# A change to a kernel

A Trainium2 kernel in raw Bass. Each change is traced through the code before it is run; then its result is given, and at the end why.

## The inputs

From the reference program:

~~~python
D_MODEL = 1024
BATCH = 1
SEQ = 256
DEPTH = 2
SSD_HEADS = 16
SSD_HEAD_DIM = 64
SSD_INNER = SSD_HEADS * SSD_HEAD_DIM
SSD_GROUPS = 2
SSD_STATE = 128
SSD_CONV = 4
SSD_CHUNK = 128
SSD_CONV_CH = SSD_INNER + 2 * SSD_GROUPS * SSD_STATE
DT_MIN = 1e-3
DT_MAX = 1e-1
SGU_WIDTH = 1024
SGU_GROUPS = 8
SGU_GROUP_DIM = SGU_WIDTH // SGU_GROUPS
SGU_CHUNK = 128
MLA_HEADS = 16
MLA_Q_RANK = 256
MLA_KV_RANK = 128
MLA_NOPE = 64
MLA_ROPE = 32
MLA_V = 64
MLA_QK = MLA_NOPE + MLA_ROPE
MLA_WIDTH = MLA_HEADS * MLA_V
ATTN_BLOCK = 128
ROPE_BASE = 10000.0
N_BRANCH = 3
IN_SSD = 2 * SSD_INNER + 2 * SSD_GROUPS * SSD_STATE + SSD_HEADS
IN_SGU = 2 * SGU_WIDTH
IN_MLA = MLA_Q_RANK + MLA_KV_RANK + MLA_ROPE
IN_GATE = N_BRANCH * D_MODEL
N_IN = IN_SSD + IN_SGU + IN_MLA + IN_GATE
FFN_DENSE = 2816
N_EXPERTS = 8
TOP_K = 2
FFN_EXPERT = 3584
N_DENSE = (DEPTH + 1) // 2
N_MOE = DEPTH // 2
EPS = 1e-6
LN_EPS = 1e-5
kernel_name = 'hybrid_ssd_sgu_mla_moe_block'
~~~

The reference program's inputs, by name, type and shape:

~~~text
x: float32 [1, 256, 1024]
mix_norm_g: float32 [2, 1024]
w_in: float32 [2, 1024, 8112]
conv_w: float32 [2, 4, 1536]
conv_b: float32 [2, 1536]
dt_bias: float32 [2, 16]
a_log: float32 [2, 16]
d_skip: float32 [2, 16]
ssd_norm_g: float32 [2, 1024]
sgu_ln_g: float32 [2, 1024]
sgu_ln_b: float32 [2, 1024]
sgu_w: float32 [2, 8, 128, 128]
sgu_b: float32 [2, 8, 128]
q_norm_g: float32 [2, 256]
w_uq: float32 [2, 256, 1536]
kv_norm_g: float32 [2, 128]
w_ukv: float32 [2, 128, 2048]
q_head_g: float32 [2, 96]
k_head_g: float32 [2, 96]
w_br_ssd: float32 [2, 1024, 1024]
w_br_sgu: float32 [2, 1024, 1024]
w_br_mla: float32 [2, 1024, 1024]
w_out: float32 [2, 1024, 1024]
ffn_norm_g: float32 [2, 1024]
ffn_w_gate: float32 [1, 1024, 2816]
ffn_w_up: float32 [1, 1024, 2816]
ffn_w_down: float32 [1, 2816, 1024]
router_w: float32 [1, 1024, 8]
moe_w_gate: float32 [1, 8, 1024, 3584]
moe_w_up: float32 [1, 8, 1024, 3584]
moe_w_down: float32 [1, 8, 3584, 1024]
~~~

## The kernel

This version passes the check below. Parts that the changes do not touch are left out, as marked.

~~~python
from contextlib import ExitStack
import concourse.bass as bass
from concourse import mybir
ALU = mybir.AluOpType
ACT = mybir.ActivationFunctionType
F32 = mybir.dt.float32
I32 = mybir.dt.int32
F32R = mybir.dt.float32r
AX = mybir.AxisListType
P = 128
NT = 2
D = 1024
KD = D // P
DEPTH = 2
HEADS = 16
HD = 64
QK = 96
NOPE = 64
HALF_ROPE = 16
CONV_CHUNKS = 12
TAPS = 4
EPS = 1e-6
LN_EPS = 1e-5
SCALE = QK ** -0.5
N = 512
SLOT = KD * N
FFN_DENSE = 2816
FFN_EXPERT = 3584
EXPERTS = 8
MAX_ITEMS = 11
ITEM_SLOTS = 16
C_Z, C_XBC, C_DT, C_U, C_V, C_LAT, C_GATE = 0, 1024, 2560, 2576, 3600, 4624, 5040
LAT = 416
ROWS = {}
# ... lines 35 to 37 left out
    ROWS[_name] = _at
    _at += _n
N_ROWS = _at
CONST = {}
# ... lines 42 to 46 left out
N_CONST = _at
# ... lines 48 to 60 left out
def psum_jobs():
    j = ["vec"] + [f"ht{t}{h}" for t in range(NT) for h in range(2)]
    j += [f"xbc{i}" for i in range(6)] + ["dt"] + ["lat0", "lat1"]
    j += ["u00", "u01"]
    j += ["cs"] + [f"xt{t}{h}" for t in range(NT) for h in range(2)] + ["bt", "cb", "latT0", "latT1"]
    j += [f"q{t}{n}" for t in range(NT) for n in range(3)]
    j += [f"kv{t}{n}" for t in range(NT) for n in range(4)]
    j += ["u10", "u11"]
    j += ["st0", "st1", "yo0", "yo1"] + [f"rb0{q}" for q in range(4)]
    j += ["v00", "v01", "yd00", "yd01"] + [f"rb1{q}" for q in range(4)]
    j += ["v10", "v11", "yd10", "yd11"] + [f"z{n}{t}" for n in range(2) for t in range(NT)] + ["wt0", "wt1"]
    j += [x for i in range(3) for x in closing_part("ssd", i)] + ["lng0", "lng1", "lnb0", "lnb1"]
    j += [x for i in range(3, 5) for x in closing_part("ssd", i)]
    j += [f"qT{t}{i}" for t in range(NT) for i in range(4)]
    j += [f"mx{t}{h}" for t in range(NT) for h in range(2)] + closing_part("sgu", 0)
    j += [f"kT{t}{i}" for t in range(NT) for i in range(4)]
    for kind, i in attention_order():
        if kind == "close":
            j += closing_part("sgu", i)
        else:
            j += [f"{kind}{i}"]
    j += closing("mla")
    j += [f"mT{t}{h}" for h in range(2) for t in range(NT)]
    j += [f"out{n}{t}" for n in range(2) for t in range(NT)]
    j += [f"ft{t}{h}" for t in range(NT) for h in range(2)]
    return j
def closing_part(br, i):
    if i == 1:
        return [f"yT_{br}{t}{h}" for t in range(NT) for h in range(2)]
    what, n = (("gate", 0), None, ("br", 0), ("gate", 1), ("br", 1))[i]
    return [f"{what}_{br}{n}{t}" for t in range(NT)]
def closing(br):
    return [x for i in range(5) for x in closing_part(br, i)]
GROUPS = [(0, 4 * q, 4) for q in range(4)] + [(1, 2 * q, 2) for q in range(8)]
def attention_order():
    out = []
    for s in range(len(GROUPS) + 2):
        if s < len(GROUPS):
            out.append(("sc", s))
        if s in (1, 3, 5, 7):
            out.append(("close", (s + 1) // 2))
        if 1 <= s <= len(GROUPS):
            out.append(("pt", s - 1))
        if s >= 2:
            out.append(("o", s - 2))
    return out
PANELS = mixer_panels()
JOBS = psum_jobs()
JOB = {name: i for i, name in enumerate(JOBS)}
assert len(JOB) == len(JOBS)
RING = 3
MOE_RING = 7
DENSE_PANELS = [(c, min(N, FFN_DENSE - c)) for c in range(0, FFN_DENSE, N)]
MOE_PANELS = [(c, N) for c in range(0, FFN_EXPERT, N)]
LAYER_USES = len(PANELS) + 3 * len(DENSE_PANELS)
LAYER_FILLS = [len(range(s, LAYER_USES, RING)) for s in range(RING)]
assert 3 * len(MOE_PANELS) % MOE_RING == 0
ITEM_USES = 3 * len(MOE_PANELS) // MOE_RING
MIXER_HI_SLOTS = 4
MIXER_AHEAD = 3
HI_SLOTS = 6
AHEAD = 4
WHOLE = ("uq", "ukv")
MIXER_PIECES = [(use, r) for use, panel in enumerate(PANELS) if panel[0] not in WHOLE for r in range(4)]
# ... lines 125 to 148 left out
NEEDED, USED = pieces_needed()
# ... lines 150 to 166 left out
    def through(self, kind, i):
        return self.first[self.at[(kind, i)] + 1]
DENSE = Split([w for _, w in DENSE_PANELS])
MOE = Split([w for _, w in MOE_PANELS])
EARLY = 4
assert len(MOE.pieces) % HI_SLOTS == 0 and EARLY <= MOE.first[1]
SCATTER_BANKS = (6, 7, 1, 3)
class Chain:
    def __init__(self, eng, sem):
        self.eng, self.sem, self.n = eng, sem, 0
    def mark(self, ins):
        self.n += 1
        ins.then_inc(self.sem, 1)
    def sync(self):
        self.eng.wait_ge(self.sem, self.n)
    def link(self, ins):
        self.mark(ins)
        self.sync()
def hybrid_trunk(nc, A, out):
    with ExitStack() as ctx:
        def sb(name, shape, dt=F32):
            return ctx.enter_context(nc.sbuf_tensor(name, shape, dt))
# ... lines 189 to 192 left out
        vec = sb("vec", [P, P])
# ... lines 194 to 199 left out
        small = sb("small", [P, 512])
# ... lines 201 to 207 left out
        ps = ctx.enter_context(nc.psum_tensor("ps", [P, 8, N], F32))
        n_pieces = [0]
        def piece(at, *shape):
            n = 1
            for s in shape:
                n *= s
            assert at + n <= free, (at, n, free)
            n_pieces[0] += 1
            v = nc.alloc_sbuf_tensor_at(f"piece{n_pieces[0]}", [P] + list(shape), F32, offset=arena_base + 4 * at)[:]
            return v, at + -(-n // 8) * 8
# ... lines 218 to 241 left out
        vs, at = piece(at, NT, D)
# ... lines 243 to 245 left out
        yT, at = piece(at, KD, NT * P)
# ... lines 247 to 268 left out
        def over(name, base, at, shape):
            return nc.alloc_sbuf_tensor_at(name, [P] + shape, F32R, offset=base + 4 * at)
# ... lines 271 to 288 left out
        def tiny(n):
            s_at[0] += n
            assert s_at[0] <= 512
            return small[:, s_at[0] - n:s_at[0]]
        def by(ap, **kw):
            (n1, s1), = [(a, b) for a, b in kw.items()]
            return ap.rearrange(f"p (a {n1}) -> p a {n1}", **{n1: s1})
# ... lines 296 to 316 left out
        mv = by(tiny(4), h=2)
        lrs = tiny(2)
        lss = tiny(2)
        def cst(name, n):
            return const[:, CONST[name]:CONST[name] + n]
        ident = cst("ident", P)
        tri = cst("tri", P)
        before = cst("before", P)
# ... lines 325 to 328 left out
        def col(name, i, n=1):
            return cols[:, ROWS[name] + i:ROWS[name] + i + n]
        def spread(ap, n):
            return ap.unsqueeze(2).to_broadcast([ap.shape[0], ap.shape[1], n])
        def repeat(ap, n):
            return ap.unsqueeze(1).to_broadcast([ap.shape[0], n, ap.shape[1]])
        def sem(name):
            return ctx.enter_context(nc.semaphore(name))
# ... lines 337 to 344 left out
        vec_used = sem("vec_used")
# ... lines 346 to 351 left out
        def local(name):
            s = sem(name)
            numbers.append(s.num)
            return s
        bank_full = local("bank_full")
# ... lines 357 to 360 left out
        S = {name: local(name) for name in (
# ... lines 362 to 369 left out
            "picked", "gathered", "xg_made", "xg_hi_made", "xg_lo_made", "wpickT_full", "wpickT_made", "y_copied", "scattered", "added", "zeroed",
            "logits", "chosen", "ranks", "gap_made", "gap_exp",
            "zeros_made")}
        assert numbers == list(range(numbers[0], numbers[0] + len(numbers)))
        cleared = range(numbers[0], numbers[-1] + 1)
        bank_uses = [len(JOBS[b::8]) for b in range(8)]
        splitters = {}
        def keep_ahead(eng, name):
            if id(eng) in splitters and JOB[name] >= JOB["xbc0"]:
                splitters[id(eng)](NEEDED[name] + (MIXER_AHEAD if NEEDED[name] != NEEDED["q00"] or JOB[name] > JOB["q00"]
                                                   else 0))
        def norm_pieces(i, step):
            return min(NEEDED["yT_ssd11"] + 4 * i + step + 4, NEEDED["br_ssd11"] + MIXER_AHEAD)
        def piece_free(eng, c):
            if c >= MIXER_HI_SLOTS:
                what, n = USED[c - MIXER_HI_SLOTS]
                if what == "job":
                    eng.wait_ge(bank_full, JOB[n] + 1)
                else:
                    eng.wait_ge(S["mixer_piece_used"], n)
        def mixer_piece(c):
            use, r = MIXER_PIECES[c]
            name, src, _, width = PANELS[use]
            sl = use % RING
            def cut(ap):
                ap = ap[:, 0:KD * width].rearrange("p (k n) -> p k n", k=KD)
                return ap[:, :, r * P:(r + 1) * P] if name.startswith("xbc") else ap[:, 2 * r:2 * r + 2, :]
            kc, n = (KD, P) if name.startswith("xbc") else (2, width)
            hi = mixer_hi[:, c % MIXER_HI_SLOTS, 0:kc * n].rearrange("p (k n) -> p k n", k=kc)
            return sl, cut(slots[sl]), hi, cut(w_lo[sl])
        def take(eng, name):
            keep_ahead(eng, name)
            eng.wait_ge(bank_full, JOB[name] + 1)
            return ps[:, JOB[name] % 8]
        def give(name, ins):
            ins.then_inc(bank_free[JOB[name] % 8], 1)
        def given(eng, name):
            keep_ahead(eng, name)
            eng.wait_ge(bank_free[JOB[name] % 8], JOB[name] // 8 + 1)
        def wait_panel(eng, split, kind, i):
            eng.wait_ge(S["panel_done"], split.at[(kind, i)] + 1)
        def split_pieces(eng, split, done_, upto, slot_of, one_piece, wait_full):
            while done_[0] < min(upto, len(split.pieces)):
                c = done_[0]
                u, at_, n, last = split.pieces[c]
                wait_full(c, u, at_ == 0)
                one_piece(w_hi[:, c % HI_SLOTS, 0:n], slot_of(u), at_, n)
                done_[0] += 1
        def hidden_in(i, tiles):
            return slice(0, 2) if tiles == 2 else slice(i % 2, i % 2 + 1)
        def hidden_free(eng, split, i, tiles):
            if i > 2 - tiles:
                wait_panel(eng, split, "down", i - (1 if tiles == 2 else 2))
        def turned_before(split, i, tiles):
            if i == 0 or (tiles == 1 and i == len(split.widths) - 1):
                return split.through("up", i)
            return split.through("down", i - 1)
        def hi_free(eng, split, c):
            if c >= HI_SLOTS:
                u, _, _, last = split.pieces[c - HI_SLOTS]
                if last:
                    eng.wait_ge(S["panel_done"], u + 1)
                else:
                    eng.wait_ge(S["piece_used"], c - HI_SLOTS + 1 - u)
        def halves(name):
            return sorted(((t, hh) for t in range(NT) for hh in range(2)), key=lambda x: JOB[f"{name}{x[0]}{x[1]}"])
        def begin(eng, turn):
            eng.wait_ge(go, turn)
            eng.sem_inc(begun, 1)
        def rows(w):
            return w.rearrange("l (k p) n -> l p k n", p=P)
        W = {"in": rows(A["w_in"]), "uq": rows(A["w_uq"]), "ukv": rows(A["w_ukv"]), "ssd": rows(A["w_br_ssd"]),
             "sgu": rows(A["w_br_sgu"]), "mla": rows(A["w_br_mla"]), "out": rows(A["w_out"])}
        chunks_of = {"uq": 2, "ukv": 1}
        def slot_view(s, kchunks, width):
            return slots[s][:, 0:kchunks * width].rearrange("p (k n) -> p k n", k=kchunks)
        uses0 = [LAYER_FILLS[s] + len(range(s, len(PANELS), RING)) for s in range(RING)] + [0] * (MOE_RING - RING)
        def dense_slot(u):
            return (len(PANELS) + u) % RING
        def moe_slot(u):
            return u % MOE_RING
        block = ctx.enter_context(nc.Block())
        @block.sync
        def _(sp):
# ... lines 454 to 456 left out
            with sp.Fori(0, DEPTH) as L:
                one = bass.ds(L, 1)
                def panel(use):
                    name, src, c, width = PANELS[use]
                    s, n = use % RING, use // RING
                    kc = chunks_of.get(src, KD)
                    sp.wait_ge(ring_used[s], L * LAYER_FILLS[s] + n + 1)
                    if c == 0:
                        sp.sem_inc(fills_begun, 1)
                    sp.dma_start(slot_view(s, kc, width),
                                 W[src][one, :, :, c:c + width].rearrange("a p k n -> p (a k) n")
                                 ).then_inc(ring_full[s], 16)
                sp.wait_ge(vec_used, L + 1)
                sp.sem_inc(fills_begun, 1)
                for name, src, n in (("mix", "mix_norm_g", 8), ("ffn", "ffn_norm_g", 8), ("conv_b", "conv_b", 12),
# ... lines 472 to 482 left out
                for i, src in enumerate(("dt_bias", "a_log", "d_skip")):
                    sp.dma_start(heads_b[:, i, :], A[src][one, :].to_broadcast([P, HEADS])).then_inc(small_in, 16)
                for i, src in enumerate(("q_head_g", "k_head_g")):
                    sp.dma_start(gain_b[:, i, :], A[src][one, :].to_broadcast([P, QK])).then_inc(small_in, 16)
                with nc.allow_non_contiguous_dma(reason="sixteen columns of each row"):
                    sp.dma_start(w_dt[:], W["in"][one, :, :, C_DT:C_DT + HEADS].rearrange("a p k n -> p (a k) n")
# ... lines 489 to 506 left out
            def moe_panel(item, u, expert):
                kind, p = MOE.order[u]
                c, width = MOE_PANELS[p]
                s, n = u % MOE_RING, u // MOE_RING
                sp.wait_ge(ring_used[s], item * ITEM_USES + (uses0[s] + n + 1))
                if kind == "down":
                    dst = slots[s].rearrange("p (k n) -> p k n", n=D)
                    w = moe_w[kind][expert, :, c // P:c // P + 4, :]
                else:
                    dst = slot_view(s, KD, width)
                    w = moe_w[kind][expert, :, :, c:c + width]
                sp.dma_start(dst, w.rearrange("a p k n -> p (a k) n")).then_inc(ring_full[s], 16)
# ... lines 519 to 538 left out
        def _(pool):
            pool.memset(vec[:], 0.0).then_inc(setup_done, 1)
            pool.memset(xin[:, :, :, 0:TAPS - 1], 0.0).then_inc(setup_done, 1)
            pool.memset(ones[:], 1.0).then_inc(setup_done, 1)
            pool.memset(small[:], 0.0).then_inc(setup_done, 1)
            pool.wait_ge(setup_done, 4)
            for s in range(MOE_RING):
# ... lines 546 to 563 left out
        def _(pe):
            turn = [0]
            unreleased = []
            def bank(name):
                i = turn[0]
                assert JOBS[i] == name, (JOBS[i], name)
                turn[0] += 1
                if i >= 8:
                    pe.wait_ge(bank_free[i % 8], i // 8)
                return ps[:, i % 8]
            def done(ins):
                ins.then_inc(bank_full, 1)
            def release():
                while unreleased:
                    s, signal, n = unreleased.pop(0)
                    pe.wait_ge(signal, n)
                    pe.sem_inc(ring_used[s], 1)
            def turn_over(name, parts):
                b = bank(name)
                at = 0
                for a in parts:
                    n, m = a.shape[0], a.shape[1]
                    last = pe.transpose(b[0:m, at:at + n], a, ident[0:n, 0:n])
                    at += n
                done(last)
            def htile(kk, t):
                return hT[:, kk, t * P:(t + 1) * P]
            def both(a_hi, a_lo):
                return lambda kk, t: (a_hi[:, kk, t * P:(t + 1) * P], a_lo[:, kk, t * P:(t + 1) * P])
            hsplit, ssplit, ysplit = both(hT_hi, hT_lo), both(ssd_hi, yT_lo), both(yT_hi, yT_lo)
            def ffn(split, tiles, slot_of, lhs, acc, before_turn=None, before_down=None, early=0):
                n_panels = len(split.widths)
                def turn_hidden(i):
                    pe.wait_ge(S["h_made"], i + 1)
                    for t in range(tiles):
                        for j in range(split.widths[i] // P):
                            last = pe.transpose(ps[:, 2 + t, j * P:(j + 1) * P], h[:, t, j * P:(j + 1) * P], ident)
                    last.then_inc(S["t_full"], 1)
                for c, (u, at_, n, ends) in enumerate(split.pieces):
# ... lines 603 to 611 left out
                    for t in range(tiles):
# ... lines 613 to 621 left out
                        else:
                            b = ps[:, (0 if kind == "gate" else 2) + t, 0:width]
                            for j in range(n // width):
# ... lines 625 to 629 left out
                                last = pe.matmul(b, a_lo, hi[:, cs_], start=False, stop=(kk == KD - 1))
                    last.then_inc(S["panel_done" if ends else "piece_used"], 1)
                    if at_ == 0:
                        release()
# ... lines 634 to 647 left out
            with pe.Fori(0, DEPTH) as L:
                turn[0] = 0
                use = [0]
                def panel(name):
                    assert PANELS[use[0]][0] == name, (PANELS[use[0]], name)
                    s, n = use[0] % RING, use[0] // RING
                    src, width = PANELS[use[0]][1], PANELS[use[0]][3]
                    use[0] += 1
                    if name in WHOLE:
                        pe.wait_ge(ring_full[s], L * (16 * LAYER_FILLS[s]) + 16 * (n + 1))
                    return s, slot_view(s, chunks_of.get(src, KD), width), width
                piece_no = [0]
                def split_piece():
                    c = piece_no[0]
                    piece_no[0] += 1
                    pe.wait_ge(S["mixer_lo_made"], c + 1)
                    return mixer_piece(c)[2:]
                def project(name, lhs):
                    s, _, width = panel(name)
                    banks = [bank(f"{name}{t}") for t in range(NT)]
                    for r in range(4):
                        hi, lo = split_piece()
                        for t in range(NT):
                            b = banks[t][:, 0:width]
                            for j in range(2):
                                kk = 2 * r + j
                                a_hi, a_lo = lhs(kk, t)
                                pe.matmul(b, a_hi, hi[:, j, :], start=(kk == 0), stop=False)
                                pe.matmul(b, a_hi, lo[:, j, :], start=False, stop=False)
                                last = pe.matmul(b, a_lo, hi[:, j, :], start=False, stop=(kk == KD - 1))
                            if r == 3:
                                done(last)
                        if r < 3:
                            last.then_inc(S["mixer_piece_used"], 1)
                        if r == 0:
                            release()
                    unreleased.append((s, bank_full, turn[0]))
                def close_part(br, i, y, ready):
                    if i == 1:
                        for t in range(NT):
                            ready(t)
                            for hh in range(2):
                                turn_over(f"yT_{br}{t}{hh}",
                                          [y[:, t, c * P:(c + 1) * P] for c in range(4 * hh, 4 * hh + 4)])
                        return
                    what, n = (("gate", 0), None, ("br", 0), ("gate", 1), ("br", 1))[i]
                    if i == 2:
                        pe.wait_ge(S["yT_lo_made"], 4 * ("ssd", "sgu", "mla").index(br) + 4)
                    project(f"{what}_{br}{n}", hsplit if what == "gate" else ssplit if br == "ssd" else ysplit)
                begin(pe, L + 1)
# ... lines 698 to 783 left out
                for c in range(NT):
# ... lines 785 to 793 left out
                    for g in range(2):
                        pe.wait_ge(S["mt_made"], 4 * c + 2 * g + 2)
                        b = bank(f"yd{c}{g}")
                        for i in range(8):
                            hh = 8 * g + i
                            last = pe.matmul(b[:, i * HD:(i + 1) * HD], mt[:, hh // 4, (hh % 4) * P:(hh % 4 + 1) * P],
                                             xs[:, c, hh * HD:(hh + 1) * HD], start=True, stop=True)
                        done(last)
                project("z0", hsplit)
                project("z1", hsplit)
                def norm_vectors():
                    for what, row in (("lng", "ln_g"), ("lnb", "ln_b")):
                        for hh in range(2):
                            b = bank(f"{what}{hh}")
                            for i in range(4):
                                r = ROWS[row] + 4 * hh + i
                                last = pe.matmul(b[:, i * P:(i + 1) * P], ident[:, r:r + 1].to_broadcast([P, P]), vec[:, :],
                                                 start=True, stop=True)
                            done(last)
                    pe.wait_ge(bank_full, turn[0])
                    pe.sem_inc(vec_used, 1)
                for i in range(2):
                    turn_over(f"wt{i}", [sgu_raw[:, g, :] for g in range(4 * i, 4 * i + 4)])
                for i in range(5):
                    close_part("ssd", i, xh, lambda t: pe.wait_ge(S["y_normed"], t + 1))
                    if i == 2:
                        release()
                        norm_vectors()
                def turn_heads(w_no, name, src):
                    for t in range(NT):
                        pe.wait_ge(S["hnorm_made"], 2 * w_no + t + 1)
                        for i in range(4):
                            turn_over(f"{name}{t}{i}",
                                      [src[:, t, hh * QK:(hh + 1) * QK] for hh in range(4 * i, 4 * i + 4)])
                def u_ready(t):
                    given(pe, f"mx{t}0")
                    given(pe, f"mx{t}1")
                turn_heads(0, "qT", q)
                given(pe, "wt0")
                given(pe, "wt1")
                for t in range(NT):
                    pe.wait_ge(S["v_normed"], t + 1)
                    for hh in range(2):
                        b = bank(f"mx{t}{hh}")
# ... lines 838 to 886 left out
                with pe.If(L < 1):
                    pe.wait_ge(S["hT_lo_made"], 4)
                    ffn(DENSE, NT, dense_slot, hsplit, lambda t, half: ps[:, 4 + 2 * t + half])
                pe.wait_ge(bank_full, len(JOBS))
                pe.sem_inc(arrived, 1)
            begin(pe, DEPTH + 1)
# ... lines 893 to 905 left out
            def gather(picks):
                pe.wait_ge(S["picked"], picks)
                for c in range(KD):
                    for t in range(NT):
                        last = pe.matmul(ps[:, 6 + c // 4, c % 4 * P:(c % 4 + 1) * P], fn[:, t, c * P:(c + 1) * P],
                                         pick[:, t, :], start=(t == 0), stop=(t == NT - 1))
                    if c % 4 == 3:
                        last.then_inc(S["gathered"], 1)
            def scatter():
                pe.wait_ge(S["y_copied"], 2)
                for j in range(4):
                    t, half = j // 2, j % 2
                    pe.matmul(ps[:, SCATTER_BANKS[j]], wpickT[:, t, :], ysb[:, half * N:(half + 1) * N],
                              start=True, stop=True).then_inc(S["scattered"], 1)
            def gather_next():
                pe.wait_ge(S["added"], 2)
                gather(1)
                pe.wait_ge(S["picked"], 2)
                for t in range(NT):
                    last = pe.transpose(ps[:, 3, t * P:(t + 1) * P], wpick[:, t, :], ident)
                last.then_inc(S["wpickT_full"], 1)
# ... lines 927 to 939 left out
        def _(act):
            def copy_out(name, out_ap, in_ap):
                give(name, act.activation(out_ap, in_ap, ACT.Copy))
            def lead(hi, s, at_, n):
                act.activation(hi, slots[s][:, at_:at_ + n], ACT.Copy).then_inc(S["hi_made"], 1)
            def ffn(split, tiles, slot_of, wait_full, at_end=None, early=0):
                made = [early]
                def ready(c, u, first):
                    if first:
                        wait_full(u)
                    hi_free(act, split, c)
                def ahead(upto):
                    split_pieces(act, split, made, upto, slot_of, lead, ready)
# ... lines 953 to 968 left out
            with act.Fori(0, DEPTH) as L:
                begin(act, L + 1)
                leads = [0]
                def lead_mixer(upto):
                    while leads[0] < min(upto, len(MIXER_PIECES)):
                        c = leads[0]
                        leads[0] += 1
                        s, value, hi, _ = mixer_piece(c)
                        use, r = MIXER_PIECES[c]
                        if r == 0:
                            act.wait_ge(ring_full[s], L * (16 * LAYER_FILLS[s]) + 16 * (use // RING + 1))
                        piece_free(act, c)
                        act.activation(hi, value, ACT.Copy).then_inc(S["mixer_hi_made"], 1)
                splitters[id(act)] = lead_mixer
                for t in range(NT):
                    act.activation(vs[:, t, :], x[:, t, :], ACT.Square, accum_out=ss[:, t:t + 1]).then_inc(S["squared"], 1)
                act.wait_ge(S["mean_made"], 1)
                act.activation(rs[:], ss[:], ACT.Sqrt).then_inc(S["rooted"], 1)
# ... lines 987 to 1020 left out
                def gelu_u(n):
                    for t in range(NT):
                        b = take(act, f"u{n}{t}")
                        give(f"u{n}{t}", act.activation(u[:, t, n * N:(n + 1) * N], b, ACT.Gelu))
# ... lines 1025 to 1071 left out
                for t in range(NT):
                    for g in range(2):
                        cut = xh[:, t, g * N:(g + 1) * N]
                        ins = act.activation(cut, cut, ACT.Copy, scale=rsg[:, t, g:g + 1])
                        if g:
                            ins.then_inc(S["y_normed"], 1)
                gates = []
                def gate_panel(br, n):
                    if gates:
                        keep_ahead(act, f"br_{gates[-1]}1")
                        act.wait_ge(S["gated"], 2 * len(gates))
                    gates.append(f"{br}{n}")
                    for t in range(NT):
                        b = take(act, f"gate_{br}{n}{t}")
                        give(f"gate_{br}{n}{t}", act.activation(gate[:, t, :], b, ACT.Sigmoid))
                def head_squares(i):
                    src, t = (q, k)[i // 2], i % 2
                    if i == 0:
                        for tt in range(NT):
                            given(act, f"q{tt}2")
                    if i == 2:
                        act.wait_ge(S["kv_copied"], 8)
                        act.wait_ge(S["kpe_made"], 2)
                    if i:
                        act.wait_ge(S["hnorm_made"], i)
                    act.activation(tmp, src[:, t, :], ACT.Square).then_inc(S["hsq_made"], 1)
                    lead_mixer(norm_pieces(i, 0))
                    act.wait_ge(S["hmean_made"], i + 1)
                    act.activation(rsh, ssh, ACT.Sqrt).then_inc(S["hroot_made"], 1)
                    lead_mixer(norm_pieces(i, 3))
                gate_panel("ssd", 0)
                for t in range(NT):
                    for hh in range(2):
                        given(act, f"yT_ssd{t}{hh}")
                        cut = (slice(None), slice(4 * hh, 4 * hh + 4), slice(t * P, (t + 1) * P))
                        act.activation(ssd_hi[cut], yT[cut], ACT.Copy).then_inc(S["yT_hi_made"], 1)
                head_squares(0)
                head_squares(1)
                gate_panel("ssd", 1)
                head_squares(2)
                head_squares(3)
                for name, dst in (("qT", qT), ("kT", kT)):
                    if dst is kT:
                        gate_panel("sgu", 0)
                    for t in range(NT):
                        for i in range(4):
                            b = take(act, f"{name}{t}{i}")
                            if dst is kT and t == 0 and i == 0:
                                act.wait_ge(S["hnorm_made"], 4)
                            copy_out(f"{name}{t}{i}", dst[0:QK, 4 * i:4 * i + 4, t * P:(t + 1) * P], by(b[0:QK, :], h=P))
                def turned(name):
                    for t, hh in halves(name):
                        b = take(act, f"{name}{t}{hh}")
                        act.activation(yT_hi[:, 4 * hh:4 * hh + 4, t * P:(t + 1) * P], by(b, h=P), ACT.Copy
                                       ).then_inc(S["yT_hi_made"], 1)
                for kind, i in attention_order():
                    if kind == "sc":
                        t, h0, nh = GROUPS[i]
                        keys = (t + 1) * P
                        keep_ahead(act, f"sc{i}")
                        act.wait_ge(S["max_made"], i + 1)
                        for j in range(nh):
                            p_ = prob[:, i % 2, j * keys:(j + 1) * keys]
                            e_ = act.activation(p_, p_, ACT.Exp, bias=nmx[:, i % 2, j:j + 1], scale=SCALE,
                                                accum_out=rsum[:, t, h0 + j:h0 + j + 1])
                        e_.then_inc(S["prob_made"], 1)
                    elif kind == "pt":
                        b = take(act, f"pt{i}")
                        if i >= 2:
                            act.wait_ge(bank_full, JOB[f"o{i - 2}"] + 1)
                        copy_out(f"pt{i}", probT[:, i % 2, :], b)
                    elif kind == "close":
# ... lines 1144 to 1158 left out
                with act.If(L < 1):
                    def dense_full(u):
                        act.wait_ge(ring_full[dense_slot(u)], 16 * ((len(PANELS) + u) // RING + 1))
# ... lines 1162 to 1166 left out
                    ffn(DENSE, NT, dense_slot, dense_full)
                act.activation(small[:, 511:512], small[:, 511:512], ACT.Copy).then_inc(act_steps, 1)
                act.wait_ge(act_steps, 2)
                act.sem_inc(arrived, 1)
            begin(act, DEPTH + 1)
            def lead_early(wait):
                for c in range(EARLY):
                    panel, at_, n, _ = MOE.pieces[c]
                    if wait:
                        hi_free(act, MOE, len(MOE.pieces) + c)
                    lead(w_hi[:, c, 0:n], moe_slot(panel), at_, n)
# ... lines 1178 to 1182 left out
            def lead_tokens():
                act.wait_ge(S["xg_made"], 2)
                act.activation(xg_hi[:], xg, ACT.Copy).then_inc(S["xg_hi_made"], 1)
            def lead_next():
                lead_tokens()
                act.wait_ge(S["wpickT_full"], 1)
                act.wait_ge(S["scattered"], 4)
                act.activation(wpickT, by(ps[:, 3, 0:NT * P], h=P), ACT.Copy).then_inc(S["wpickT_made"], 1)
# ... lines 1191 to 1198 left out
                def moe_full(u):
                    s = moe_slot(u)
                    act.wait_ge(ring_full[s], item * (16 * ITEM_USES) + 16 * (uses0[s] + u // MOE_RING + 1))
# ... lines 1202 to 1211 left out
        def _(dve):
            chain = Chain(dve, dve_steps)
            mark, link, sync = chain.mark, chain.link, chain.sync
            def rest(hi, s, at_, n):
                dve.tensor_tensor(w_lo[s][:, at_:at_ + n], slots[s][:, at_:at_ + n], hi.bitcast(F32), ALU.subtract
                                  ).then_inc(S["lo_made"], 1)
            def rest_early(made_before):
                for c in range(EARLY):
                    u, at_, n, _ = MOE.pieces[c]
                    dve.wait_ge(S["hi_made"], made_before + c + 1)
                    rest(w_hi[:, c, 0:n], moe_slot(u), at_, n)
                dve.wait_ge(S["lo_made"], made_before + EARLY)
            def ffn(split, tiles, slot_of, after=None, tokens=None, early=0):
                made = [early]
                def ready(c, u, first):
                    dve.wait_ge(S["hi_made"], c + 1 - early)
                def ahead(upto):
                    split_pieces(dve, split, made, upto, slot_of, rest, ready)
# ... lines 1230 to 1248 left out
            def root_mean(sums, n, eps, signal):
                dve.tensor_scalar(sums, sums, 1.0 / n, eps, ALU.mult, ALU.add).then_inc(signal, 1)
            dve.wait_ge(const_in, 48)
            dve.wait_ge(setup_done, 4)
            with dve.Fori(0, DEPTH) as L:
                chain.n = 0
                begin(dve, L + 1)
                rests = [0]
                def rest_mixer(upto):
                    while rests[0] < min(upto, len(MIXER_PIECES)):
                        c = rests[0]
                        rests[0] += 1
                        _, value, hi, lo = mixer_piece(c)
                        dve.wait_ge(S["mixer_hi_made"], c + 1)
                        dve.tensor_tensor(lo, value, hi.bitcast(F32), ALU.subtract).then_inc(S["mixer_lo_made"], 1)
                splitters[id(dve)] = rest_mixer
                b = take(dve, "vec")
                give("vec", dve.tensor_copy(cols[:], b[:, 0:N_ROWS]))
# ... lines 1267 to 1284 left out
                for i in range(6):
# ... lines 1286 to 1290 left out
                    for tap in range(TAPS):
                        for j in range(2):
# ... lines 1293 to 1297 left out
                            else:
                                ins = dve.scalar_tensor_tensor(xc[:, c, :], src, w, xc[:, c, :], ALU.mult, ALU.add)
                                if tap == TAPS - 1 and j == 1:
                                    ins.then_inc(S["conv_made"], 1)
                                else:
                                    mark(ins)
# ... lines 1304 to 1361 left out
                for c in range(NT):
                    for qd in range(5):
                        if qd < 4:
                            b = take(dve, f"rb{c}{qd}")
                            if c:
                                dve.wait_ge(bank_full, JOB[f"yd0{qd // 2}"] + 1)
                            for i in range(4):
                                hh = 4 * qd + i
# ... lines 1370 to 1400 left out
                for t in range(NT):
                    mark(dve.bn_aggr(mv[:, t, :], bn[:, t, :, :].rearrange("p a b -> p (a b)")))
                sync()
                dve.tensor_scalar(by(lss, h=1), mv[:, :, 1:2], LN_EPS, None, ALU.add).then_inc(S["var_made"], 1)
                dve.wait_ge(S["yroot_made"], 1)
                dve.reciprocal(rsg, rsg).then_inc(S["y_scale_made"], 1)
                dve.wait_ge(S["vroot_made"], 1)
                link(dve.reciprocal(lrs, lrs))
                for t in range(NT):
                    mark(dve.tensor_scalar(vs[:, t, :], vs[:, t, :], mv[:, t, 0:1], lrs[:, t:t + 1],
                                           ALU.subtract, ALU.mult))
                sync()
                for t in range(NT):
                    for hh in range(2):
                        b = take(dve, f"yT_ssd{t}{hh}")
                        give(f"yT_ssd{t}{hh}", dve.tensor_tensor(yT[:, 4 * hh:4 * hh + 4, t * P:(t + 1) * P], by(b, h=P),
                                                                 spread(col("ssd", 4 * hh, 4), P), ALU.mult))
                for t in range(NT):
                    for hh in range(2):
                        cut = (slice(None), slice(4 * hh, 4 * hh + 4), slice(t * P, (t + 1) * P))
                        dve.wait_ge(S["yT_hi_made"], 2 * t + hh + 1)
                        dve.tensor_tensor(yT_lo[cut], yT[cut], ssd_hi[cut].bitcast(F32), ALU.subtract
                                          ).then_inc(S["yT_lo_made"], 1)
                turned_so_far = [4]
                def turned(name):
                    for t, hh in halves(name):
                        cut = (slice(None), slice(4 * hh, 4 * hh + 4), slice(t * P, (t + 1) * P))
                        b = take(dve, f"{name}{t}{hh}")
                        turned_so_far[0] += 1
                        dve.wait_ge(S["yT_hi_made"], turned_so_far[0])
                        give(f"{name}{t}{hh}", dve.tensor_tensor(yT_lo[cut], by(b, h=P), yT_hi[cut].bitcast(F32),
                                                                 ALU.subtract))
                    given(dve, f"{name}11")
                    dve.tensor_copy(small[:, 509:510], small[:, 510:511]).then_inc(S["yT_lo_made"], 4)
                def merge(br, n):
                    for t in range(NT):
                        b = take(dve, f"br_{br}{n}{t}")
                        given(dve, f"gate_{br}{n}{t}")
                        cut = merged[:, t, n * N:(n + 1) * N]
                        if br == "ssd":
                            give(f"br_{br}{n}{t}", dve.tensor_tensor(cut, b, gate[:, t, :], ALU.mult))
                            given(dve, f"br_{br}{n}{t}")
                            dve.tensor_copy(small[:, 509:510], small[:, 510:511]).then_inc(S["gated"], 1)
                        else:
                            give(f"br_{br}{n}{t}", dve.tensor_tensor(gate[:, t, :], b, gate[:, t, :], ALU.mult))
                            given(dve, f"br_{br}{n}{t}")
                            dve.tensor_tensor(cut, cut, gate[:, t, :], ALU.add).then_inc(S["gated"], 1)
                def head_norm(i):
                    src, t = (q, k)[i // 2], i % 2
                    a = by(src[:, t, :], h=QK)
                    dve.wait_ge(S["hsq_made"], i + 1)
                    link(dve.tensor_reduce(ssh, by(tmp, h=QK), AX.X, ALU.add))
                    rest_mixer(norm_pieces(i, 0))
                    root_mean(ssh, QK, EPS, S["hmean_made"])
                    dve.wait_ge(S["hroot_made"], i + 1)
                    link(dve.reciprocal(rsh, rsh))
                    link(dve.tensor_tensor(a, a, spread(rsh, QK), ALU.mult))
                    rest_mixer(norm_pieces(i, 1))
                    link(dve.tensor_tensor(a, a, repeat(gain_b[:, i // 2, :], HEADS), ALU.mult))
                    rest_mixer(norm_pieces(i, 2))
                    x1, x2 = a[:, :, NOPE:NOPE + HALF_ROPE], a[:, :, NOPE + HALF_ROPE:QK]
                    cs_, sn_ = repeat(cos[:, t, :], HEADS), repeat(sin[:, t, :], HEADS)
                    r = tmp[:, 0:4 * HEADS * HALF_ROPE].rearrange("p (a h c) -> p a h c", a=4, h=HEADS)
                    for j, (m, n) in enumerate(((x1, cs_), (x2, sn_), (x1, sn_), (x2, cs_))):
                        mark(dve.tensor_tensor(r[:, j], m, n, ALU.mult))
                    sync()
                    mark(dve.tensor_tensor(x1, r[:, 0], r[:, 1], ALU.subtract))
                    dve.tensor_tensor(x2, r[:, 2], r[:, 3], ALU.add).then_inc(S["hnorm_made"], 1)
                    rest_mixer(norm_pieces(i, 3))
                head_norm(0)
                for what, op in (("lng", ALU.mult), ("lnb", ALU.add)):
                    for hh in range(2):
                        b = take(dve, f"{what}{hh}")
                        for t in range(NT):
                            if what == "lnb":
                                given(dve, f"lng{hh}")
                            cut = vs[:, t, hh * N:(hh + 1) * N]
                            ins = dve.tensor_tensor(cut, b, cut, op)
                            if t == 1:
                                give(f"{what}{hh}", ins)
                            else:
                                mark(ins)
                    sync()
                given(dve, "lnb0")
                given(dve, "lnb1")
                dve.tensor_copy(small[:, 510:511], mv[:, 0, 0:1]).then_inc(S["v_normed"], 2)
                head_norm(1)
                merge("ssd", 0)
                keep_ahead(dve, "gate_ssd11")
                head_norm(2)
                merge("ssd", 1)
                head_norm(3)
                for t in range(NT):
                    for n in range(2):
                        given(dve, f"u{n}{t}")
# ... lines 1496 to 1504 left out
                for kind, i in attention_order():
# ... lines 1506 to 1515 left out
                    if kind == "sc":
                        b = take(dve, f"sc{i}")
                        if i >= 2:
                            dve.wait_ge(bank_full, JOB[f"pt{i - 2}"] + 1)
                        pr = by(prob[:, i % 2, :], h=keys)
                        give(f"sc{i}", dve.tensor_tensor(pr, by(b, h=keys), repeat(mask[:, 2 * P - keys:], nh), ALU.add))
# ... lines 1522 to 1528 left out
                    else:
# ... lines 1530 to 1534 left out
                        given(dve, f"o{i}")
                        dve.tensor_copy(small[:, 509:510], small[:, 510:511]).then_inc(S["o_made"], 1)
                turned("yT_mla")
                merge("mla", 0)
# ... lines 1539 to 1576 left out
            def r(n):
                return route[:, n]
# ... lines 1579 to 1582 left out
            def wide(a):
                return a.to_broadcast([P, NT, EXPERTS])
            def choose(logits, top, out_):
                link(dve.tensor_reduce(top, logits, AX.X, ALU.max))
                link(dve.tensor_tensor(r(6), logits, wide(top), ALU.is_equal))
                link(dve.scalar_tensor_tensor(r(7), expert2, float(EXPERTS), r(6), ALU.subtract, ALU.mult))
                link(dve.tensor_reduce(low, r(7), AX.X, ALU.min))
                link(dve.tensor_tensor(out_, r(7), wide(low), ALU.is_equal))
# ... lines 1591 to 1639 left out
            def pick_tokens(i):
                for t in range(NT):
                    ins = dve.tensor_scalar(pick[:, t, :], slot_no, pos_item[:, t, i], None, ALU.is_equal)
                ins.then_inc(S["picked"], 1)
            def take_tokens():
                for hh in range(2):
                    dve.wait_ge(S["gathered"], hh + 1)
                    dve.tensor_tensor(xg[:, 4 * hh:4 * hh + 4, :], by(ps[:, 6 + hh], h=P), spread(col("ffn", 4 * hh, 4), P),
                                      ALU.mult).then_inc(S["xg_made"], 1)
            def rest_of_tokens():
                dve.wait_ge(S["xg_hi_made"], 1)
                dve.tensor_tensor(xg_lo[:], xg, xg_hi[:].bitcast(F32), ALU.subtract).then_inc(S["xg_lo_made"], 1)
            def add_outputs(signal):
                for j in range(4):
                    t, half = j // 2, j % 2
                    dve.wait_ge(S["scattered"], j + 1)
                    cut = x[:, t, half * N:(half + 1) * N]
                    ins = dve.tensor_tensor(cut, ps[:, SCATTER_BANKS[j]], cut, ALU.add)
                    if half:
                        ins.then_inc(signal, 1)
            pick_tokens(slice(0, 1))
            dve.memset(ps[:, 4:6, :], 0.0)
# ... lines 1662 to 1669 left out
            with dve.Fori(0, n_items) as item:
                begin(dve, item + (DEPTH + 2))
                dve.tensor_copy(ysb[:, N:2 * N], ps[:, 5]).then_inc(S["y_copied"], 1)
                def after(i):
                    if i == 0:
                        add_outputs(S["added"])
                    if i == len(MOE_PANELS) - 3:
                        pick_tokens(bass.ds(item + 1, 1))
                        for t in range(NT):
                            ins = dve.tensor_scalar(wpick[:, t, :], slot_no, pos_item[:, t, bass.ds(item, 1)],
                                                    w_item[:, t, bass.ds(item, 1)], ALU.is_equal, ALU.mult)
                        ins.then_inc(S["picked"], 1)
                    if i == len(MOE_PANELS) - 1:
                        rest_of_tokens()
# ... lines 1684 to 1692 left out
_INS = ["x", "mix_norm_g", "w_in", "conv_w", "conv_b", "dt_bias", "a_log", "d_skip", "ssd_norm_g", "sgu_ln_g",
# ... lines 1694 to 1715 left out
def kernel(**inputs):
# ... lines 1717 to 1721 left out
    for name in _INS + ["const"]:
        a = constant_table() if name == "const" else np.ascontiguousarray(inputs[name])
        arrays[f"in_{name}"] = a
        aps[name] = nc.dram_tensor(f"in_{name}", a.shape, mybir.dt.from_np(a.dtype), kind="ExternalInput").ap()
    out = nc.dram_tensor("out_0", (1, NT * P, D), F32, kind="ExternalOutput").ap()
# ... lines 1727 to 1729 left out
~~~

## The check

Each version is built for the chip and then run in the instruction-level simulator with its race detector on. The run must end, and the outputs must be finite and agree with the reference within bounds. A version can fail by a data race, a semaphore race, a deadlock, NaN or inf, wrong values, a read of memory that it has not written, or a refusal by the build. The simulator fills memory that was never written with NaN and refuses most reads of bytes that still belong to an earlier tile. The race detector takes semaphore waits and drains, with what follows from them, as order. Queue order serves between TensorE's matmuls and transposes, except in the row-tile case below; on another engine it does not order a compute instruction's write after an earlier compute instruction's read, whatever the distance. It also counts as data races, when nothing orders them, two engines on one PSUM bank and 32-partition quadrant, reads included; two matmuls from different row tiles of one tiling mode into one bank and quadrant; and two Pool instructions in which different Q7 cores both read or both write the same 16 partitions, the cores being counted from each operand's start partition. A wait on an engine's compute instruction covers its earlier compute instructions. Most reads of SBUF or PSUM bytes last written under another tensor's name are refused, padding included.

## Change 1, to the kernel above

~~~diff
--- before.py
+++ after.py
@@ -68,9 +68,8 @@
     j += ["u10", "u11"]
     j += ["st0", "st1", "yo0", "yo1"] + [f"rb0{q}" for q in range(4)]
     j += ["v00", "v01", "yd00", "yd01"] + [f"rb1{q}" for q in range(4)]
-    j += ["v10", "v11", "yd10", "yd11"] + [f"z{n}{t}" for n in range(2) for t in range(NT)] + ["wt0", "wt1"]
-    j += [x for i in range(3) for x in closing_part("ssd", i)] + ["lng0", "lng1", "lnb0", "lnb1"]
-    j += [x for i in range(3, 5) for x in closing_part("ssd", i)]
+    j += ["v10", "v11", "yd10", "yd11"] + [f"z{n}{t}" for n in range(2) for t in range(NT)] + ["wt0", "wt1", "lng0", "lng1", "lnb0", "lnb1"]
+    j += closing("ssd")
     j += [f"qT{t}{i}" for t in range(NT) for i in range(4)]
     j += [f"mx{t}{h}" for t in range(NT) for h in range(2)] + closing_part("sgu", 0)
     j += [f"kT{t}{i}" for t in range(NT) for i in range(4)]
@@ -376,6 +375,9 @@
         splitters = {}
         def keep_ahead(eng, name):
             if id(eng) in splitters and JOB[name] >= JOB["xbc0"]:
+                if name[:2] in ("yT", "mT"):
+                    splitters[id(eng)](NEEDED[name])
+                    return
                 splitters[id(eng)](NEEDED[name] + (MIXER_AHEAD if NEEDED[name] != NEEDED["q00"] or JOB[name] > JOB["q00"]
                                                    else 0))
         def norm_pieces(i, step):
@@ -801,24 +803,20 @@
                         done(last)
                 project("z0", hsplit)
                 project("z1", hsplit)
-                def norm_vectors():
-                    for what, row in (("lng", "ln_g"), ("lnb", "ln_b")):
-                        for hh in range(2):
-                            b = bank(f"{what}{hh}")
-                            for i in range(4):
-                                r = ROWS[row] + 4 * hh + i
-                                last = pe.matmul(b[:, i * P:(i + 1) * P], ident[:, r:r + 1].to_broadcast([P, P]), vec[:, :],
-                                                 start=True, stop=True)
-                            done(last)
-                    pe.wait_ge(bank_full, turn[0])
-                    pe.sem_inc(vec_used, 1)
                 for i in range(2):
                     turn_over(f"wt{i}", [sgu_raw[:, g, :] for g in range(4 * i, 4 * i + 4)])
+                for what, row in (("lng", "ln_g"), ("lnb", "ln_b")):
+                    for hh in range(2):
+                        b = bank(f"{what}{hh}")
+                        for i in range(4):
+                            r = ROWS[row] + 4 * hh + i
+                            last = pe.matmul(b[:, i * P:(i + 1) * P], ident[:, r:r + 1].to_broadcast([P, P]), vec[:, :],
+                                             start=True, stop=True)
+                        done(last)
+                pe.wait_ge(bank_full, turn[0])
+                pe.sem_inc(vec_used, 1)
                 for i in range(5):
                     close_part("ssd", i, xh, lambda t: pe.wait_ge(S["y_normed"], t + 1))
-                    if i == 2:
-                        release()
-                        norm_vectors()
                 def turn_heads(w_no, name, src):
                     for t in range(NT):
                         pe.wait_ge(S["hnorm_made"], 2 * w_no + t + 1)
@@ -1105,6 +1103,7 @@
                         given(act, f"yT_ssd{t}{hh}")
                         cut = (slice(None), slice(4 * hh, 4 * hh + 4), slice(t * P, (t + 1) * P))
                         act.activation(ssd_hi[cut], yT[cut], ACT.Copy).then_inc(S["yT_hi_made"], 1)
+                lead_mixer(NEEDED["yT_ssd11"] + MIXER_AHEAD)
                 head_squares(0)
                 head_squares(1)
                 gate_panel("ssd", 1)
@@ -1124,6 +1123,7 @@
                         b = take(act, f"{name}{t}{hh}")
                         act.activation(yT_hi[:, 4 * hh:4 * hh + 4, t * P:(t + 1) * P], by(b, h=P), ACT.Copy
                                        ).then_inc(S["yT_hi_made"], 1)
+                    lead_mixer(NEEDED[f"{name}11"] + MIXER_AHEAD)
                 for kind, i in attention_order():
                     if kind == "sc":
                         t, h0, nh = GROUPS[i]
@@ -1410,6 +1410,22 @@
                     mark(dve.tensor_scalar(vs[:, t, :], vs[:, t, :], mv[:, t, 0:1], lrs[:, t:t + 1],
                                            ALU.subtract, ALU.mult))
                 sync()
+                for what, op in (("lng", ALU.mult), ("lnb", ALU.add)):
+                    for hh in range(2):
+                        b = take(dve, f"{what}{hh}")
+                        for t in range(NT):
+                            if what == "lnb":
+                                given(dve, f"lng{hh}")
+                            cut = vs[:, t, hh * N:(hh + 1) * N]
+                            ins = dve.tensor_tensor(cut, b, cut, op)
+                            if t == 1:
+                                give(f"{what}{hh}", ins)
+                            else:
+                                mark(ins)
+                    sync()
+                given(dve, "lnb0")
+                given(dve, "lnb1")
+                dve.tensor_copy(small[:, 510:511], mv[:, 0, 0:1]).then_inc(S["v_normed"], 2)
                 for t in range(NT):
                     for hh in range(2):
                         b = take(dve, f"yT_ssd{t}{hh}")
@@ -1421,6 +1437,7 @@
                         dve.wait_ge(S["yT_hi_made"], 2 * t + hh + 1)
                         dve.tensor_tensor(yT_lo[cut], yT[cut], ssd_hi[cut].bitcast(F32), ALU.subtract
                                           ).then_inc(S["yT_lo_made"], 1)
+                rest_mixer(NEEDED["yT_ssd11"] + MIXER_AHEAD)
                 turned_so_far = [4]
                 def turned(name):
                     for t, hh in halves(name):
@@ -1432,6 +1449,7 @@
                                                                  ALU.subtract))
                     given(dve, f"{name}11")
                     dve.tensor_copy(small[:, 509:510], small[:, 510:511]).then_inc(S["yT_lo_made"], 4)
+                    rest_mixer(NEEDED[f"{name}11"] + MIXER_AHEAD)
                 def merge(br, n):
                     for t in range(NT):
                         b = take(dve, f"br_{br}{n}{t}")
@@ -1468,22 +1486,6 @@
                     dve.tensor_tensor(x2, r[:, 2], r[:, 3], ALU.add).then_inc(S["hnorm_made"], 1)
                     rest_mixer(norm_pieces(i, 3))
                 head_norm(0)
-                for what, op in (("lng", ALU.mult), ("lnb", ALU.add)):
-                    for hh in range(2):
-                        b = take(dve, f"{what}{hh}")
-                        for t in range(NT):
-                            if what == "lnb":
-                                given(dve, f"lng{hh}")
-                            cut = vs[:, t, hh * N:(hh + 1) * N]
-                            ins = dve.tensor_tensor(cut, b, cut, op)
-                            if t == 1:
-                                give(f"{what}{hh}", ins)
-                            else:
-                                mark(ins)
-                    sync()
-                given(dve, "lnb0")
-                given(dve, "lnb1")
-                dve.tensor_copy(small[:, 510:511], mv[:, 0, 0:1]).then_inc(S["v_normed"], 2)
                 head_norm(1)
                 merge("ssd", 0)
                 keep_ahead(dve, "gate_ssd11")
~~~

### Trace

1. The diff, hunk by hunk.
- `psum_jobs`: `lng0..lnb1` move from after `br_ssd0` to after `wt1`. The banks of the jobs between change.
- `keep_ahead`: for names beginning `yT` or `mT`, splitting goes only to `NEEDED[name]`.
- PE: the norm-vector matmuls and the `vec_used` increment move before `close_part("ssd", 0)`. An explicit `release()` after part 2 goes.
- ACT: `lead_mixer(NEEDED["yT_ssd11"] + MIXER_AHEAD)` is added after the `ssd_hi` copies, and a like call at the end of `turned`.
- DVE: the `vs` gain and bias block, with the `v_normed` increment, moves before the `yT_ssd` takes. `rest_mixer` calls are added after the `yT_ssd` subtractions and in `turned`. The old block between `head_norm(0)` and `head_norm(1)` goes.

2. Job numbers. `vec` is 0, `ht` 1-4, `xbc` 5-10, `dt` 11, `lat` 12-13, `u0` 14-15, `cs` 16, `xt` 17-20, `bt` 21, `cb` 22, `latT` 23-24, `q` 25-30, `kv` 31-38, `u1` 39-40, `st/yo` 41-44, `rb0` 45-48, `v0` 49-50, `yd0` 51-52, `rb1` 53-56, `v1` 57-58, `yd1` 59-60, `z` 61-64, `wt` 65-66. New: `lng` 67-68 (banks 3, 4), `lnb` 69-70 (5, 6), `gate_ssd0` 71-72 (7, 0), `yT_ssd` 73-76 (1-4), `br_ssd0` 77-78 (5, 6), `gate_ssd1` 79-80 (7, 0), `br_ssd1` 81-82 (1, 2). From `gate_ssd1` on, numbers equal the old ones. The PE traces `wt`, `lng`, `lnb`, then parts 0 to 4, so `assert JOBS[i] == name` holds.

3. Can the PE stall for a bank that is freed too late? `lng0` waits `bank_free[3] >= 8`, the release of `yd10`. `lng1` needs `yd11`, `lnb0` needs `z00`, `lnb1` needs `z01`. `gate_ssd0` needs `z10` and `z11`. All belong to the SSD output, which is finished before the `rsg` statistics.
 `yT_ssd00` (73, bank 1) now needs `wt0`; formerly it sat at 69 and needed `z00`. The taker of `wt` is in a left-out line. In the old order job 73 was `br_ssd00`, which `merge("ssd", 0)` takes, so `wt0` was released before that merge. The printed ACT and DVE code from the group scaling and `bn_aggr` up to it contains no `wt` take, and GpSimd cannot read PSUM, so the release lies earlier still. `yT_ssd10` and `yT_ssd11` need `lng0` and `lng1`; `br_ssd0` needs `lnb0` and `lnb1`. DVE gives those four before it takes any `yT`.

4. Does DVE at `take(dve, "lng0")` wait on something behind itself? `keep_ahead` asks `rest_mixer` for the pieces through `z1` plus 3, that is r = 0..2 of `gate_ssd0`; any wait it makes there is at most for their `mixer_hi_made`. ACT leads these at the latest in `take(act, "gate_ssd00")`. Before that it needs `y_scale_made`, which DVE has already issued. Piece r of the gate waits for piece r of `z1` to be used, and that is finished. The matmuls of `lng` read only `ident` and `vec`. No cycle.
 How `pieces_needed` counts is partly left out; the readings here take it as a running count over the job order.

5. Call N the pieces through `gate_ssd0`. ACT at `gate_ssd00` leads to N+3. Its last piece, r = 2 of `br_ssd0`, waits for r = 2 of the gate to be used. The PE needs that piece's rest, which DVE has made by the time it takes `lng0`. The gate's r = 3 rest comes at the latest with `take(dve, "yT_ssd00")`, through the new branch's `NEEDED[name]`, exactly N. Its hi part needs only `z1` finished. So `gate_ssd0` ends, ACT passes `bank_full`, and the PE goes on to `yT`.

6. Then `br_ssd0`. The PE waits `yT_lo_made >= 4`; DVE makes these after ACT's four `yT_hi_made`, and ACT waits on `given(act, "yT_ssd..")`, e.g. `bank_free[1] >= 10` for job 73, the tenth use of bank 1. DVE's added `rest_mixer(N+3)` supplies r = 0..2, whose hi parts exist. ACT's added call finds nothing left to do.
 `norm_pieces(0, 0)` is N+4; `norm_pieces(0, 3)` is N+7, which needs r = 2 of `br_ssd0` used. DVE has made that rest. `norm_pieces(1, 0)` is N+8 and waits for job `br_ssd01`; its banks 5 and 6 are free since the `lnb` gives. The removed DVE takes asked for through `br_ssd0` plus 3, again N+7, already reached by `norm_pieces(0, 3)`.

7. Ring slots: does the removed `release()` starve SP? `z1` stays unreleased across `lng`, until r = 0 of `gate_ssd0`. With `z0`, `z1`, `gate0`, `br0` in ring order, `br0` reuses `z0`'s slot, released at r = 0 of `z1`. `gate1` reuses `z1`'s, wanted first at N+5. `br_ssd0` is released at r = 0 of `gate_ssd1`, and its slot is wanted only past `br_ssd1`. `mixer_panels` is partly left out, but this order follows the projections, whose names are asserted.

8. `vec`: the PE waits `bank_full >= 71` before `pe.sem_inc(vec_used, 1)`, which covers the last `lnb1` matmul. Later printed mixer work reads `cols`, not `vec`. SP's next wait on it is `vec_used, L + 1` at the head of the next layer. One increment per layer remains.

9. The moved DVE block. `vs` is written by `mark`ed `tensor_scalar` and then `sync()`. The `lng` multiplies follow; t = 0 is marked, t = 1 is covered by `given(dve, "lng..")`, and `sync()` stands before `lnb`. `given(dve, "lnb0")` and `lnb1` precede the `v_normed` increment. The operands are one PSUM bank and one SBUF tensor, as before. The write of column 510 precedes every `merge` read, with the links of `head_norm(0)` between.

10. Which waits went with the removed block? `head_norm(1)` starts with `dve.wait_ge(S["hsq_made"], 2)`. ACT reaches that Square only after `hnorm_made >= 1`, the increment on the x2 add of `head_norm(0)`. Thus `tmp` and the x1 write are ordered. `ssh` was read by ACT's Sqrt before `hroot_made`, and its DVE writes are behind the same chain.

11. PSUM sharing after renumbering: each bank passes through `bank_free`. DVE on 3-6 runs beside PE or ACT on 7, 0. `given(dve, "gate_ssd00")` waits `bank_free[7] >= 9`; ACT's next give there comes only after `gated >= 2`. The wait cannot be confused.

12. `turned` for `sgu` and `mla`. DVE at `sc` takes for `sgu` runs three pieces beyond `NEEDED`, which already holds the gate, so these are the branch's first three; for `mla`, the `o` takes run three pieces beyond `NEEDED`, the `yT` take completes the gate, and the new tail call gives the branch's first three. For `mT` the callers are left out. Even the old take split only three of the out pieces, so later calls must carry the rest anyway, and the tail of `turned` restores those three if it serves `mT`.

13. Weighing: no fault was found. The riskiest new dependency is `yT_ssd00` on `wt0` in bank 1, closed by step 3's argument from `merge("ssd", 0)`. The reduced look-ahead is closed by the added `rest_mixer(NEEDED["yT_ssd11"] + MIXER_AHEAD)`. Some risk stays in unseen overlays and in `pieces_needed`. The forecast is a pass.

Verdict before the run: it passes the check (chance of passing: 88 in 100).

### Result

The version deadlocked.

~~~text
DeadlockException: Deadlock detected!
simulate(): machine quiescent with 11 timeline(s) still parked — deadlock:
  Core 0: PE waits for DVE, DVE waits for ACT, ACT waits for PE.
  The program has branches, so an instruction said to be still to come may never run.
  Core 0: PE is stuck at I-2717 (EventSemaphore, just before kernel.py:588): gated (Sem165) is 10 and must be >= 12. DVE I-6263 (TensorCopy, kernel.py:1461) adds 1 on each pass of its loop, and DVE is stuck in that loop at I-6652; 11 more instructions would add to it.
  Core 0: DVE is stuck at I-6652 (TensorTensor, kernel.py:1263): mixer_hi_made (Sem185) is 88 and must be >= 89. ACT I-4692 (Activation, kernel.py:979) adds 1 on each pass of its loop, and ACT is stuck in that loop at I-5262; 95 more instructions would add to it.
  Core 0: ACT is stuck at I-5262 (Activation, kernel.py:1124): bank_full (Sem125) is 165 and must be >= 166. PE I-660 (Matmult, kernel.py:701) adds 1 on each pass of its loop, and PE is stuck in that loop at I-2717; 174 more instructions w
~~~

## Trying a fix

The last message line is cut. ACT's `bank_full` 166 is job 165, `mT01`: `mT00` and `mT10` are 163 and 164. PE has finished those and waits for `gated` 12, the last `merge("mla", 1)`. DVE, likely at that merge's first `take`, asks through `br_mla1` plus `MIXER_AHEAD`. The projections named in `JOBS` give 22 split panels up to there, 88 pieces, so `mixer_hi_made` 89 is the first output piece. ACT stops at 88: the new `"mT"` branch gives only `NEEDED[name]`, and the added tail `lead_mixer` comes after all four takes. Step 12 treated that tail as sufficient. ACT must lead 89 to 91 before waiting for `mT01`; its ordinary take at `mT00` did. `yT` can stay short: ACT's preceding gate take already leads three pieces beyond that same count.

~~~diff
--- before.py
+++ after.py
@@ -376,5 +376,5 @@
         def keep_ahead(eng, name):
             if id(eng) in splitters and JOB[name] >= JOB["xbc0"]:
-                if name[:2] in ("yT", "mT"):
+                if name[:2] == "yT":
                     splitters[id(eng)](NEEDED[name])
                     return
~~~

ACT now leads pieces 89 to 91 at `mT00`. They need only r = 0 to 2 of `br_mla1` used, whose rests DVE makes in order before waiting for its bank. DVE then reaches `gated` 12 and PE turns `mT01`. The added tail calls find nothing left for `mT`, and no count changes. This restores the passing kernel's order at the output. The run got through every `yT` part before; the left-out output and later code keep some risk. Chance of passing: 92 in 100.

The patched version passed the check.

The run confirms that the `mT` cap closed the cycle; it was not run on a chip. The patch cures the fault and gives up the shortened look-ahead for `mT`. The added tail calls were not tested alone. The forecast's "They need only r = 0 to 2 of `br_mla1` used" is false: at `r == 0` ACT also waits for `ring_full[s]`. The place of DVE's wait and the 22 panels rest on left-out lines.

## Why change 1 failed

The rule comes from the code: a producer must not park before making what a consumer upstream of its own wait demands. Before the change, `take(act, "mT00")` itself led the three pieces past `NEEDED[name]`, before any wait that depends on the end of `merge("mla", 1)`. A chip would hang too; the Trainium skill's page on debugging hangs names unsatisfiable semaphore waits as a cause.

The trace in hindsight. Step 12 went wrong. It said of `mT` that "the tail of `turned` restores those three if it serves `mT`", and did not ask whether ACT could reach that tail. It also leaned on the old take splitting "only three of the out pieces"; those three were exactly what DVE needed.

The printed code was enough to raise the cycle. The job order `for h in range(2) for t in range(NT)` and the sort in `halves` put both first-half jobs before the second-half ones, and `merge` writes `merged[:, t, n * N:(n + 1) * N]`, so the second half hangs on the second merge.

Steps 4 to 6 compared hi and rest demands for `ssd`, and the comparison was not repeated at the `mla` end. The counts in step 2 hold. Step 13 repeated the error when it said that the reduced look-ahead is closed by the added `rest_mixer(NEEDED["yT_ssd11"] + MIXER_AHEAD)`: that call is on DVE and serves only `ssd`, and it does nothing for ACT's cap at the `mT` takes. The trace named no fault at all.

To carry over. When a change lowers how far one engine prepares ahead and makes it up after a group of waits, compare that limit with what the consuming engine still demands, at each wait inside the group. Do this for every name that the new condition matches, since `yT` and `mT` sit differently against the merges.
